# A change to a kernel

A Trainium2 kernel in Tile for eight cores. Each change is traced through the code before it is run; then its result is given, and at the end why.

## The inputs

From the reference program:

~~~python
D_MODEL = 1024
BATCH = 1
SEQ = 1024
DEPTH = 1
CTX_LEN = 256
GRID_W = 64
EPS = 1e-6
N_MOD = 6
A_WIDTH = D_MODEL
A_GROUPS = 8
A_GROUP_DIM = A_WIDTH // A_GROUPS
A_CHUNK = 128
B_HEADS = 4
B_DK = D_MODEL // 2 // B_HEADS
B_DV = D_MODEL // B_HEADS
B_QK_WIDTH = B_HEADS * B_DK
B_V_WIDTH = B_HEADS * B_DV
GATE_RANK = 16
GATE_TEMP = 16.0
GLA_CHUNK = 64
D_FF = ((8 * D_MODEL // 3 + 255) // 256) * 256
IN_SIZES = (A_WIDTH, A_WIDTH, B_QK_WIDTH, B_QK_WIDTH, B_V_WIDTH, B_V_WIDTH,
            GATE_RANK, GATE_RANK, D_MODEL, D_MODEL)
kernel_name = "hybrid_gmlp_gla_diffusion_block"
_first_inputs = setup_float32
_narrow_inputs = setup_float32
~~~

The reference program's inputs, by name, type and shape, before any split over the cores:

~~~text
x: bfloat16 [1, 1024, 1024]
c: bfloat16 [1, 1024]
ctx: bfloat16 [1, 256, 1024]
c_ctx: bfloat16 [1024]
w_ada: bfloat16 [1, 1024, 6144]
b_ada: bfloat16 [1, 6144]
norm1_g: bfloat16 [1, 1024]
w_in: bfloat16 [1, 1024, 7200]
ln_v_g: bfloat16 [1, 1024]
ln_v_b: bfloat16 [1, 1024]
w_spatial: bfloat16 [1, 8, 128, 128]
b_spatial: bfloat16 [1, 8, 128]
w_alpha_f: bfloat16 [1, 16, 512]
b_alpha_f: bfloat16 [1, 512]
w_alpha_b: bfloat16 [1, 16, 512]
b_alpha_b: bfloat16 [1, 512]
gla_norm_g: bfloat16 [1, 1024]
w_branch_a: bfloat16 [1, 1024, 1024]
w_branch_b: bfloat16 [1, 1024, 1024]
w_out: bfloat16 [1, 1024, 1024]
norm2_g: bfloat16 [1, 1024]
w_ffn_in: bfloat16 [1, 1024, 5632]
w_ffn_out: bfloat16 [1, 2816, 1024]
final_norm_g: bfloat16 [1024]
~~~

## The kernel

This version passes the check below. Parts that the changes do not touch are left out, as marked.

~~~python
from contextlib import ExitStack
from concourse import mybir
import concourse.bass as bass
BF = mybir.dt.bfloat16
F32 = mybir.dt.float32
AF = mybir.ActivationFunctionType
ALU = mybir.AluOpType
AX = mybir.AxisListType
ALL8 = ("core_a", "core_b", "hbm")
GROUPS = [list(range(8))]
EPS = 1e-6
N_LAT = 8
N_BLK = 10
def input_shard_spec():
    return {
        "x": (None, ALL8, None),
        "ctx": (None, ALL8, None),
        "c": (None, ALL8),
        "c_ctx": (ALL8,),
        "w_ada": (None, ALL8, None),
        "ln_v_g": (None, ALL8),
        "ln_v_b": (None, ALL8),
        "w_spatial": (None, ALL8, None, None),
        "b_spatial": (None, ALL8, None),
        "gla_norm_g": (None, ALL8),
    }
def kernel(tc, ins, outs):
    nc = tc.nc
    pid = nc.sync.partition_id()
    with (
        tc.sbuf_pool(name="const", bufs=1) as cp,
        tc.sbuf_pool(name="rot", bufs=2) as rp,
        tc.sbuf_pool(name="shared", bufs=1) as hp,
        tc.tile_pool(name="psum", bufs=1, space=bass.MemoryType.PSUM) as pp,
        tc.manual_schedule(),
        ExitStack() as stack,
        ExitStack() as stackb,
    ):
        wp = stack.enter_context(tc.sbuf_pool(name="phase1", bufs=1, reuse_waits="tile"))
        bp = stackb.enter_context(tc.sbuf_pool(name="phase1b", bufs=1, reuse_waits="tile"))
        def mm_ps(name="mm", dt=F32, shape=(128, 512)):
            return pp.tile(list(shape), dt, name=name, tag="mm", bufs=3)
        xt = cp.tile([128, 1024], BF, name="xt")
        ct = wp.tile([32, 1024], BF, name="ct", tag="qT")
        cc = cp.tile([128, 2], BF, name="cc")
        wada = bp.tile([128, 2048], BF, name="wada", tag="hck")
        wada2 = wp.tile([128, 4096], BF, name="wada2", tag="t8")
        vec = cp.tile([128, 128], BF, name="vec")
        walpha = cp.tile([33, 256], BF, name="walpha")
        walls = cp.tile([33, 4, 2, 128], BF, name="walls")
        ones = cp.tile([128, 128], BF, name="ones")
        warm = cp.tile([128, 1], BF, name="warm")
        nc.vector.memset(ones[:], 1.0)
        nc.sync.dma_start(out=cc[:, 0:1], in_=ins["c"][0].unsqueeze(1))
        nc.sync.dma_start(out=xt[:], in_=ins["x"][0])
        nc.scalar.dma_start(out=cc[:, 1:2], in_=ins["c_ctx"][:].unsqueeze(1))
        nc.scalar.dma_start(out=ct[:], in_=ins["ctx"][0])
        nc.sync.dma_start(out=wada[:], in_=ins["w_ada"][0][:, 0:2048])
        nc.scalar.activation(warm[:], ones[:, 0:1], AF.Tanh)
        nc.vector.memset(walls[:], 0.0)
        nc.vector.memset(walpha[:], 0.0)
        nc.vector.memset(vec[:], 0.0)
        wina = bp.tile([128, 8, 32], BF, name="wina")
        winv = bp.tile([128, 8, 384], BF, name="winv")
        winq = bp.tile([128, 8, 640], BF, name="winq")
        wv = ins["w_in"][0].rearrange("(k p) f -> p k f", p=128)
        hd = (pid // 2) * 128
        ow = pid * 128
        nc.sync.dma_start(out=wina[:], in_=wv[:, :, 5120:5152])
        nc.sync.dma_start(out=winv[:, :, 128:256], in_=wv[:, :, bass.ds(ow + 3072, 128)])
        nc.sync.dma_start(out=winv[:, :, 256:384], in_=wv[:, :, bass.ds(hd + 2560, 128)])
        nc.sync.dma_start(out=vec[0:8, :], in_=ins["norm1_g"][0].rearrange("(a b) -> a b", b=128))
        nc.sync.dma_start(out=vec[8:56, :], in_=ins["b_ada"][0].rearrange("(a b) -> a b", b=128))
        for d, (w, b) in enumerate((("w_alpha_f", "b_alpha_f"), ("w_alpha_b", "b_alpha_b"))):
            nc.sync.dma_start(out=walpha[16 * d:16 * d + 16, 128 * d:128 * d + 128], in_=ins[w][0][:, bass.ds(hd, 128)])
            nc.sync.dma_start(out=walpha[32:33, 128 * d:128 * d + 128], in_=ins[b][:, bass.ds(hd, 128)])
        lngb = cp.tile([128, 2, 128], BF, name="lngb")
        wsp = cp.tile([128, 128], BF, name="wsp")
        bsp = cp.tile([1, 128], BF, name="bsp")
        wbig = {}
        fgb = cp.tile([128, 1024], BF, name="fgb")
# ... lines 82 to 84 left out
        so = ins["w_ffn_out"][0].rearrange("(f p) c -> p f c", p=128)
        def load_wfi(pool, after=None):
            j = len(wfi)
            n = fsizes[j]
            t = pool.tile([128, 8, 2, n * 128], BF, name=f"wfi{j}", tag=f"wfi{j % 5}")
            if after is not None:
                nc.gpsimd.tensor_copy(t[0:1, 0, 0, 0:1], after)
            for two in range(2):
                for h in range(2):
                    nc.sync.dma_start(out=t[:, 4 * h:4 * h + 4, two, :],
                                      in_=si[:, 4 * h:4 * h + 4, two, 512 * j:512 * j + n * 128])
            wfi.append(t)
        def load_wfo():
            j = len(wfo)
            n = (8, 8, 6)[j]
            t = hp.tile([128, n, 1024], BF, name=f"wfo{j}", tag=("w_branch_a", "w_branch_b", "w_out")[j])
            for h in range(n // 2):
                nc.sync.dma_start(out=t[:, 2 * h:2 * h + 2, :], in_=so[:, 8 * j + 2 * h:8 * j + 2 * h + 2, :])
            wfo.append(t)
        def gated_loads(after):
            nc.gpsimd.tensor_copy(winv[0:1, 0, 0:1], after)
            nc.sync.dma_start(out=winv[:, :, 0:128], in_=wv[:, :, bass.ds(ow + 1024, 128)])
            for at, col in ((0, hd + 2048), (256, ow + 4096), (128, ow), (384, ow + 5152), (512, ow + 6176)):
                nc.sync.dma_start(out=winq[:, :, at:at + 128], in_=wv[:, :, bass.ds(col, 128)])
            nc.sync.dma_start(out=wada2[:], in_=ins["w_ada"][0][:, 2048:6144])
            nc.sync.dma_start(out=vec[56:64, :], in_=ins["norm2_g"][0].rearrange("(a b) -> a b", b=128))
            nc.sync.dma_start(out=vec[74:75, :], in_=ins["gla_norm_g"][:, :])
            nc.sync.dma_start(out=lngb[:, 0, :], in_=ins["ln_v_g"][0].partition_broadcast(128))
            nc.sync.dma_start(out=lngb[:, 1, :], in_=ins["ln_v_b"][0].partition_broadcast(128))
            nc.sync.dma_start(out=wsp[:], in_=ins["w_spatial"][0, 0])
            nc.sync.dma_start(out=bsp[:], in_=ins["b_spatial"][0])
            load_big("w_branch_a")
            load_big("w_branch_b")
            load_big("w_out")
        def load_big(nm, after=None):
                t = hp.tile([128, 8, 1024], BF, name=nm, tag=nm)
                src = ins[nm][0].rearrange("(k p) f -> p k f", p=128)
                if after is not None:
                    nc.gpsimd.tensor_copy(t[0:1, 0, 0:1], after)
                for h in range(4):
                    nc.sync.dma_start(out=t[:, 2 * h:2 * h + 2, :], in_=src[:, 2 * h:2 * h + 2, :])
                wbig[nm] = t
        ident = cp.tile([128, 128], BF, name="ident")
        masks = cp.tile([128, 2, 128], BF, name="masks")
        mcum = cp.tile([128, 2, 128], BF, name="mcum")
        msuf = cp.tile([128, 2, 128], BF, name="msuf")
        mtot = cp.tile([128, 3], BF, name="mtot")
        nhalf = cp.tile([128, 8], F32, name="nhalf")
        ssx = cp.tile([128, 2], F32, name="ssx")
        nc.vector.memset(nhalf[:], -0.5)
        nc.gpsimd.affine_select(out=ident[:], in_=ones[:], pattern=[[-1, 128]], compare_op=ALU.is_equal,
                                fill=0.0, base=0, channel_multiplier=1)
        nc.gpsimd.affine_select(out=masks[:, 0, :], in_=ones[:], pattern=[[1, 128]], compare_op=ALU.is_ge,
                                fill=0.0, base=0, channel_multiplier=-1)
        nc.gpsimd.affine_select(out=masks[:, 1, :], in_=ones[:], pattern=[[-1, 128]], compare_op=ALU.is_ge,
                                fill=0.0, base=0, channel_multiplier=1)
        for d, (w, b) in enumerate((("w_alpha_f", "b_alpha_f"), ("w_alpha_b", "b_alpha_b"))):
            nc.gpsimd.dma_start(out=walls[16 * d:16 * d + 16, :, d, :], in_=ins[w][0].rearrange("p (h c) -> p h c", h=4))
            nc.gpsimd.dma_start(out=walls[32:33, :, d, :], in_=ins[b].rearrange("p (h c) -> p h c", h=4))
        def powm(out, in_, scale):
            nc.vector.tensor_scalar(out, in_, scale, EPS, op0=ALU.mult, op1=ALU.add)
            nc.gpsimd.tensor_tensor(out, out, nhalf[0:out.shape[0], 0:out.shape[1]], ALU.pow)
        afab = wp.tile([33, 384], BF, name="afab")
        ada1 = cp.tile([128, 32], F32, name="ada1")
        ada1g = cp.tile([128, 8, 32], F32, name="ada1g")
        hcm = cp.tile([128, 8, 32], BF, name="hcm")
        hlm = wp.tile([128, 1024], BF, name="hlm", tag="e3")
        hc = bp.tile([128, 8, 256], BF, name="hc")
        hl = bp.tile([128, 8, 1024], BF, name="hl")
        vecT = cp.tile([128, 128], F32, name="vecT")
        scr = wp.tile([128, 1024], BF, name="scr", tag="e0")
        scrc = wp.tile([32, 1024], BF, name="scrc", tag="kkt")
        xn = wp.tile([128, 1024], BF, name="xn", tag="e1")
        cn = wp.tile([32, 1024], BF, name="cn", tag="e2")
        rsx = cp.tile([128, 2], F32, name="rsx")
        sil = cp.tile([128, 2], BF, name="sil")
        thc = cp.tile([128, 2], F32, name="thc")
        la = wp.tile([128, N_BLK, 2, 128], BF, name="la", tag="la")
        lao = wp.tile([128, 4, 2, 256], BF, name="lao", tag="attm")
        hom = wp.tile([128, 8, 128], BF, name="hom", tag="e1")
        with tc.collective(replica_groups=GROUPS, shared_outs=[ada1g[:], hc[:], hl[:], la[:, 2:10]], sems=5) as cl:
            nc.vector.memset(afab[32:33, :], 1.0)
            nc.scalar.activation(scr[:], xt[:], AF.Square, accum_out=ssx[:, 0:1])
            nc.scalar.activation(thc[:], cc[:], AF.Tanh, scale=0.5)
            nc.scalar.activation(warm[:], ones[:, 0:1], AF.Softplus)
            nc.vector.scalar_tensor_tensor(scrc[:], ct[:], 1.0, ct[:], op0=ALU.mult, op1=ALU.mult,
                                           accum_out=ssx[0:32, 1:2])
            powm(rsx[:, 0:1], ssx[:, 0:1], 1.0 / 1024)
            nc.vector.tensor_scalar(thc[:], thc[:], 0.5, 0.5, op0=ALU.mult, op1=ALU.add)
            nc.vector.tensor_tensor(sil[:], thc[:], cc[:], ALU.mult)
            powm(rsx[0:32, 1:2], ssx[0:32, 1:2], 1.0 / 1024)
            nc.vector.tensor_scalar(xn[:], xt[:], rsx[:, 0:1], None, op0=ALU.mult)
            nc.vector.tensor_scalar(cn[:], ct[:], rsx[0:32, 1:2], None, op0=ALU.mult)
            psa = mm_ps()
            for m in range(16):
                nc.tensor.matmul(psa[:, 2 * m:2 * m + 2], wada[:, m * 128:(m + 1) * 128], sil[:], start=True, stop=True)
            nc.vector.tensor_copy(ada1[:], psa[:, 0:32])
            n0 = cl.remote_dma_broadcast_einops(ada1g[:], ada1[:], remote_sem=cl.sems[0], repeat="R p f -> S p R f")
            psx = [pp.tile([128, 4, 128], BF, name=f"psx{i}", tag="mm", bufs=3) for i in range(2)]
            for k in range(8):
                nc.tensor.transpose(psx[k // 4][:, k % 4, :], xn[:, k * 128:(k + 1) * 128], ident[:])
            nc.vector.tensor_copy(hlm[:, 0:512], psx[0][:].rearrange("p k t -> p (k t)"))
            n2 = cl.remote_dma_broadcast_einops(hl[:, :, 0:512], hlm[:, 0:512], remote_sem=cl.sems[2],
                                                repeat="R p f -> S p R f")
            nc.scalar.activation(hlm[:, 512:1024], psx[1][:].rearrange("p k t -> p (k t)"), AF.Copy)
            psc = pp.tile([128, 8, 128], BF, name="psc", tag="tp", bufs=1)
            for k in range(8):
                nc.tensor.transpose(psc[:, k, 0:32], cn[:, k * 128:(k + 1) * 128], ident[0:32, 0:32])
            nc.vector.tensor_copy(hcm[:], psc[:, :, 0:32])
            n1 = cl.remote_dma_broadcast_einops(hc[:], hcm[:].rearrange("p k t -> p (k t)"), remote_sem=cl.sems[1],
                                                repeat="R p f -> S p R f")
            n3 = cl.remote_dma_broadcast_einops(hl[:, :, 512:1024], hlm[:, 512:1024], remote_sem=cl.sems[3],
                                                repeat="R p f -> S p R f")
            nc.vector.tensor_scalar(msuf[:], masks[:], -1.0, 1.0, op0=ALU.mult, op1=ALU.add)
            nc.vector.tensor_copy(mcum[:], masks[:])
            nc.vector.tensor_scalar(mcum[0:64, 0, :], masks[0:64, 0, :], 1.0, None, op0=ALU.subtract)
            nc.vector.tensor_scalar(mcum[64:128, 1, :], masks[64:128, 1, :], 1.0, None, op0=ALU.subtract)
            nc.vector.memset(mtot[:], 1.0)
            nc.vector.memset(mtot[64:128, 0:1], 0.0)
            nc.vector.memset(mtot[0:64, 2:3], 0.0)
            psv = pp.tile([128, 128], BF, name="psv", tag="mm", bufs=3)
            nc.tensor.transpose(psv[:, 0:64], vec[0:64, :], ident[0:64, 0:64])
            nc.vector.tensor_copy(vecT[:, 0:56], psv[:, 0:56])
            cl.wait_inc(cl.sems[0], n0, acquire=[ada1g[:]])
            am = cp.tile([128, 16, 2], F32, name="am")
            nc.vector.tensor_reduce(am[:].rearrange("p a b -> p (a b)"), ada1g[:].rearrange("p r f -> p f r"),
                                    AX.X, ALU.add)
            gs1 = cp.tile([128, 2, 8], F32, name="gs1")
            sh1 = cp.tile([128, 2, 8], F32, name="sh1")
            for v in range(2):
                nc.vector.scalar_tensor_tensor(gs1[:, v, :], am[:, 8:16, v], 1.0, vecT[:, 16:24], op0=ALU.add, op1=ALU.add)
                nc.vector.tensor_tensor(sh1[:, v, :], am[:, 0:8, v], vecT[:, 8:16], ALU.add)
            for v in range(2):
                nc.vector.tensor_tensor(gs1[:, v, :], gs1[:, v, :], vecT[:, 0:8], ALU.mult)
            hl4 = hl[:].rearrange("p r (k t) -> p r k t", k=8)
            def shift_scale(eng, o, src, v, k):
                if eng == 0:
                    nc.vector.tensor_scalar(o, src, gs1[:, v, k:k + 1], sh1[:, v, k:k + 1], op0=ALU.mult, op1=ALU.add)
                elif eng == 1:
                    nc.scalar.activation(o, src, AF.Identity, scale=gs1[:, v, k:k + 1], bias=sh1[:, v, k:k + 1])
                else:
                    nc.gpsimd.tensor_scalar(o, src, gs1[:, v, k:k + 1], sh1[:, v, k:k + 1], op0=ALU.mult, op1=ALU.add)
            def modulate(n, ks):
                for k in ks:
                    o = hl4[:, 4 * n:4 * n + 4, k, :]
                    shift_scale((0, 0, 1, 2)[k % 4], o, o, 0, k)
            for k in range(8):
                shift_scale((0, 0, 1, 0, 0, 1, 0, 2)[k], hom[:, k, :], hlm[:, k * 128:(k + 1) * 128], 0, k)
            ps = mm_ps()
            for k in range(8):
                nc.tensor.matmul(ps[0:32, 0:128], wina[:, k, :], hom[:, k, :], start=(k == 0), stop=(k == 7))
            nc.vector.tensor_copy(afab[0:32, 256:384], ps[0:32, 0:128])
            cl.wait_inc(cl.sems[2], n2, acquire=[hl[:, :, 0:512]])
            modulate(0, range(4))
            for hh in range(2):
                ps = mm_ps()
                nc.tensor.matmul(ps[:], afab[:, 256:384],
                                 walls[:, 2 * hh:2 * hh + 2, :, :].rearrange("p a b c -> p (a b c)"), start=True, stop=True)
                p3 = ps[:].rearrange("p (h c) -> p h c", h=2)
                nc.scalar.activation(lao[:, 2 * hh:2 * hh + 2, 0, :], p3, AF.Softplus, scale=-1.0)
                nc.gpsimd.tensor_copy(lao[:, 2 * hh:2 * hh + 2, 1, :], lao[:, 2 * hh:2 * hh + 2, 0, :])
            n4 = cl.remote_dma_broadcast_einops(la[:, 2:10].rearrange("p r d c -> p r (d c)"),
                                                lao[:].rearrange("p h j c -> p (h j) c"), remote_sem=cl.sems[4],
                                                rearrange="R P S F -> S P R F")
            gated_loads(gs1[0:1, 0, 0:1])
            cl.wait_inc(cl.sems[1], n1, acquire=[hc[:]])
            cl.wait_inc(cl.sems[3], n3, acquire=[hl[:, :, 512:1024]])
            cl.wait_inc(cl.sems[4], n4, acquire=[la[:, 2:10]])
        hck = bp.tile([128, 8, 256], BF, name="hck", tag="hck")
        hcv = hc[:].rearrange("p r (k t) -> p k r t", k=8)
        for k in range(8):
            shift_scale((0, 0, 1, 0, 0, 0, 1, 0)[k], hck[:, k, :].rearrange("p (r t) -> p r t", r=8), hcv[:, k], 1, k)
        modulate(1, range(4))
        modulate(0, range(4, 8))
        modulate(1, range(4, 8))
        attm2 = wp.tile([128, 2, 8, 128], BF, name="attm", tag="attm")
        attm = [attm2[:, d] for d in range(2)]
        for d in range(2):
            nc.gpsimd.memset(attm[d], 0.0)
        def proj(w, m, n):
            ps = mm_ps()
            o3 = ps[0:m, :].rearrange("p (r t) -> p r t", r=4)
            for k in range(8):
                nc.tensor.matmul(o3, w[:, k, :], hl4[:, 4 * n:4 * n + 4, k, :], start=(k == 0), stop=(k == 7))
            return ps[0:m, :]
        vk = wp.tile([128, 2, 256], BF, name="vk")
        vt = wp.tile([128, 8, 256], BF, name="vt")
        kT = wp.tile([128, 1024], BF, name="kT", tag="kT")
        qT = wp.tile([128, 1024], BF, name="qT", tag="qT")
        def zbank(b0):
            ps = pp.tile([128, 512], F32, name="z", tag="kk", bufs=2)
            for i in range(2):
                nc.tensor.matmul(ps[:, i * 256:(i + 1) * 256], afab[:, (b0 + i) * 128:(b0 + i + 1) * 128], walpha[:],
                                 start=True, stop=True)
            nc.scalar.activation(la[:, b0:b0 + 2, :, :].rearrange("p a b c -> p (a b c)"), ps[:], AF.Softplus, scale=-1.0)
        ps = mm_ps()
        for k in range(8):
            nc.tensor.matmul(ps[0:32, 0:256], wina[:, k, :], hck[:, k, :], start=(k == 0), stop=(k == 7))
        nc.vector.tensor_copy(afab[0:32, 0:256], ps[0:32, 0:256])
        ps = mm_ps()
        for b in range(2):
            for k in range(8):
                nc.tensor.matmul(ps[:, b * 256:(b + 1) * 256], hck[:, k, b * 128:(b + 1) * 128], winv[:, k, 128:384],
                                 start=(k == 0), stop=(k == 7))
        nc.vector.tensor_copy(vk[:].rearrange("p a b -> p (a b)"), ps[:])
        zbank(0)
        def proj_k(n):
            nc.vector.tensor_copy(kT[:, n * 512:(n + 1) * 512], proj(winv[:, :, 256:384], 128, n))
        def proj_v(p):
            ps = mm_ps()
            for r2 in range(2):
                for k in range(8):
                    nc.tensor.matmul(ps[:, r2 * 256:(r2 + 1) * 256], hl4[:, 2 * p + r2, k, :], winv[:, k, 0:256],
                                     start=(k == 0), stop=(k == 7))
            nc.vector.tensor_copy(vt[:, 2 * p:2 * p + 2, :].rearrange("p a b -> p (a b)"), ps[:])
        def vnat(b):
            return vk[:, b, 0:128] if b < 2 else vt[:, b - 2, 128:256]
        proj_k(0)
        proj_k(1)
        tot = pp.tile([128, 2, N_BLK, 2], F32, name="tot", tag="tp", bufs=1)
        for d in range(2):
            for b in range(N_BLK):
                nc.tensor.matmul(tot[:, d, b, :], la[:, b, d, :], mtot[:, d:d + 2], start=True, stop=True)
        ee = cp.tile([128, 2, N_BLK, 2], F32, name="ee")
        nc.scalar.activation(ee[:], tot[:], AF.Exp, scale=-1.0 / 16)
        kst = [wp.tile([128, N_BLK, 128], BF, name=f"kst{d}") for d in range(2)]
        kk = wp.tile([128, 8, 128], BF, name="kkt", tag="kkt")
        def k_state(b0, bn):
            for d in range(2):
                ps = mm_ps()
                o = ps[:, 0:bn * 128].rearrange("p (b c) -> p b c", b=bn)
                nc.tensor.matmul(o, msuf[:, d, :], la[:, b0:b0 + bn, d, :], start=True, stop=True)
                nc.scalar.activation(kst[d][:, b0:b0 + bn, :], o, AF.Exp, scale=-1.0 / 16)
                src = vk[:, :, 128:256] if b0 == 0 else kk[:, b0 - 2:b0 - 2 + bn, :]
                nc.vector.tensor_tensor(kst[d][:, b0:b0 + bn, :], kst[d][:, b0:b0 + bn, :], src, ALU.mult)
        k_state(0, 2)
        proj_v(0)
        ps = pp.tile([128, 8, 128], BF, name="pst", tag="tp", bufs=1)
        for b in range(8):
            nc.tensor.transpose(ps[:, b, :], kT[:, b * 128:(b + 1) * 128], ident[:])
        nc.vector.tensor_copy(kk[:], ps[:])
        k_state(2, 4)
# ... lines 327 to 329 left out
        sall2 = bp.tile([128, 2, 8, 128], BF, name="sall", tag="hck")
        sall = [sall2[:, d] for d in range(2)]
        tprev = [None, None]
        order = [list(range(10)), [1, 0] + list(range(9, 1, -1))]
        def gla_step(s):
            ps = pp.tile([128, 2, 128], F32, name="kk", tag="kk", bufs=2)
# ... lines 336 to 339 left out
            for d in range(2):
                b = order[d][s]
                if s >= 2:
                    mid = ee[:, d, b, d:d + 1]
                    nc.scalar.activation(sall[d][:, b - 2, :], tprev[d][:], AF.Copy, scale=mid)
                if s == 9:
                    continue
                t = rp.tile([128, 128], F32, name=f"T{d}", bufs=3)
                if s == 0:
                    nc.vector.tensor_copy(t[:], ps[:, d, :])
                else:
                    nc.vector.scalar_tensor_tensor(t[:], tprev[d][:], ee[:, d, b, 1 - d:2 - d], ps[:, d, :],
                                                   op0=ALU.mult, op1=ALU.add)
                tprev[d] = t
        qdec = [wp.tile([128, 1024], BF, name=f"qdec{d}", tag=f"e{d}") for d in range(2)]
        kinv = [wp.tile([128, 1024], BF, name=f"kinv{d}", tag=f"e{2 + d}") for d in range(2)]
        def decays(g):
            sl = slice(g * 512, (g + 1) * 512)
            for d in range(2):
                ps = mm_ps()
                for b in range(4):
                    nc.tensor.matmul(ps[:, b * 128:(b + 1) * 128], la[:, 2 + 4 * g + b, d, :], mcum[:, d, :],
                                     start=True, stop=True)
                nc.scalar.activation(qdec[d][:, sl], ps[:], AF.Exp, scale=-1.0 / 16)
                nc.scalar.activation(kinv[d][:, sl], ps[:], AF.Exp, scale=1.0 / 16)
                nc.vector.tensor_tensor(kinv[d][:, sl], kinv[d][:, sl], kT[:, sl], ALU.mult)
        def proj_q(n):
            sl = slice(n * 512, (n + 1) * 512)
            nc.vector.tensor_scalar(qT[:, sl], proj(winq[:, :, 0:128], 128, n), 128.0 ** -0.5, None, op0=ALU.mult)
            for d in range(2):
                nc.vector.tensor_tensor(qdec[d][:, sl], qdec[d][:, sl], qT[:, sl], ALU.mult)
        gv = wp.tile([128, 8, 128], BF, name="gv")
        bst = cp.tile([128, 8, 6], F32, name="bst")
        bstg = cp.tile([128, 8, 48], F32, name="bstg")
        ada2 = cp.tile([128, 32], F32, name="ada2")
        ada2g = cp.tile([128, 8, 32], F32, name="ada2g")
        wspT = cp.tile([128, 128], BF, name="wspT")
        A2A = "R P S F -> S P R F"
        def gla_att(d, g):
            ps = mm_ps()
            p3 = ps[:].rearrange("p (a b) -> p a b", a=4)
# ... lines 381 to 391 left out
        with tc.collective(replica_groups=GROUPS, shared_outs=[bstg[:], ada2g[:]], sems=2) as cl:
# ... lines 393 to 412 left out
            load_wfi(hp)
            cl.wait_inc(cl.sems[1], n2, acquire=[ada2g[:]])
            cl.wait_inc(cl.sems[0], n, acquire=[bstg[:]])
        late = wp.tile([128, 4, 1024], BF, name="late", tag="t8")
        uT, sr, th = late[:, 0, :], late[:, 1, :], late[:, 2, :]
        vln = late[:, 3, :].rearrange("p (r c) -> p r c", r=8)
        osq = th
        a2g = [wp.tile([128, 8, 128], BF, name=f"a2g{i}", tag=("kT", "la")[i]) for i in range(2)]
        a2a = wp.tile([128, 8, 128], BF, name="a2a", tag="qT")
        braw = wp.tile([128, 1024], BF, name="braw", tag="kkt")
        def proj_r(n):
            ps = proj(winq[:, :, 256:384], 128, n)
            sl = slice(n * 512, (n + 1) * 512)
            nc.scalar.activation(th[:, sl], ps, AF.Tanh, scale=0.5)
            nc.vector.scalar_tensor_tensor(sr[:, sl], th[:, sl], 1.0, ps, op0=ALU.add, op1=ALU.mult)
        def proj_u(n):
            nc.scalar.activation(uT[:, n * 512:(n + 1) * 512], proj(winq[:, :, 128:256], 128, n), AF.Gelu)
        def proj_g(gi, n):
            ps = proj(winq[:, :, 384 + gi * 128:512 + gi * 128], 128, n)
            nc.scalar.activation(a2g[gi][:, 4 * n:4 * n + 4, :], ps.rearrange("p (r t) -> p r t", r=4), AF.Sigmoid)
        def gla_o(g):
            po = pp.tile([128, 512], F32, name="po", tag="o", bufs=2)
# ... lines 435 to 449 left out
        pst = pp.tile([128, 8, 128], BF, name="pst2", tag="tp", bufs=1)
# ... lines 451 to 455 left out
        mv = cp.tile([128, 8, 2], F32, name="mv")
        rsv = cp.tile([128, 8], F32, name="rsv")
# ... lines 458 to 475 left out
        nmr = cp.tile([128, 8], F32, name="nmr")
# ... lines 477 to 483 left out
        ad = hp.tile([128, 8, 128], BF, name="ad")
        bd = hp.tile([128, 8, 128], BF, name="bd")
        gd = [hp.tile([128, 8, 128], BF, name=f"gd{i}") for i in range(2)]
        ssd = cp.tile([128, 8, 1], F32, name="ssd")
        sso = cp.tile([128, 8], F32, name="sso")
        bT = hp.tile([128, 8, 128], BF, name="bT")
        am2 = cp.tile([128, 32], F32, name="am2")
        gs2 = cp.tile([128, 8], F32, name="gs2")
        gb = [cp.tile([128, 1024], BF, name=f"gb{i}") for i in range(2)]
        def dgs(vals, c, tag="dg", bufs=4):
            dg = rp.tile([128, 4, 128], BF, name=tag, bufs=bufs)
            for m in range(4):
                nc.scalar.activation(dg[:, m, :], ident[:], AF.Copy, scale=vals[:, c + m:c + m + 1])
            return dg
        def row_ps(dg):
            ps = pp.tile([128, 512], F32, name="row", tag="kk", bufs=2)
            nc.tensor.matmul(ps[:], ones[:], dg[:].rearrange("p a b -> p (a b)"), start=True, stop=True)
            return ps
        def row_out(out, h, ps):
            nc.scalar.activation(out[:, h * 512:(h + 1) * 512], ps[:], AF.Copy)
        with tc.collective(replica_groups=GROUPS, shared_outs=[bd[:], ssd[:], ad[:], gd[0][:], gd[1][:]], sems=5) as cl:
# ... lines 505 to 532 left out
            nc.vector.scalar_tensor_tensor(gs2[:], am2[:, 16:24], 1.0, vecT[:, 56:64], op0=ALU.add, op1=ALU.mult)
            cl.wait_inc(cl.sems[0], ns, acquire=[ssd[:]])
            rso = cp.tile([128, 4], F32, name="rso")
            s3 = ssd[:].rearrange("p (h two) o -> p h (two o)", two=2)
            nc.vector.tensor_tensor(rso[:].unsqueeze(2), s3[:, :, 0:1], s3[:, :, 1:2], ALU.add)
            powm(rso[:], rso[:], 1.0 / 256)
            diag = rp.tile([128, 4, 128], BF, name="dg", bufs=4)
# ... lines 540 to 542 left out
            ng1 = cl.remote_dma_broadcast_einops(gd[1][:], a2g[1][:], remote_sem=cl.sems[4], rearrange=A2A)
            cl.wait_inc(cl.sems[1], nb, acquire=[bd[:]])
            cl.wait_inc(cl.sems[2], na, acquire=[ad[:]])
            cl.wait_inc(cl.sems[3], ng0, acquire=[gd[0][:]])
            cl.wait_inc(cl.sems[4], ng1, acquire=[gd[1][:]])
        stackb.close()
        stack.close()
        p2 = stack.enter_context(tc.sbuf_pool(name="phase2", bufs=1, reuse_waits="tile"))
        wp = p2
        yT = wp.tile([128, 8, 128], BF, name="yT")
        ty = wp.tile([128, 8, 128], BF, name="ty", tag="m1")
        def branch(w, src, gate, out, g):
            ps = mm_ps()
            for m in range(4):
                mc = slice((4 * g + m) * 128, (4 * g + m + 1) * 128)
                for k in range(8):
                    nc.tensor.matmul(ps[:, m * 128:(m + 1) * 128], w[:, k, mc], src[:, k, :],
                                     start=(k == 0), stop=(k == 7))
            gl = slice(4 * g, 4 * g + 4)
            nc.vector.tensor_tensor(out[:, gl, :], ps[:].rearrange("p (m t) -> p m t", m=4), gate[:, gl, :], ALU.mult)
        load_wfi(p2, after=am2[0:1, 0:1])
# ... lines 564 to 575 left out
        gs2r = wp.tile([128, 1024], BF, name="gs2r")
# ... lines 577 to 588 left out
        x1 = wp.tile([128, 1024], F32, name="x1")
        scr2 = wp.tile([128, 512], BF, name="scr2")
        ss2 = cp.tile([128, 4], F32, name="ss2")
        def residual(out, ps, sl, gate, res, name):
            t = p2.tile([128, 512], F32, name="tres", bufs=2)
            w = sl.stop - sl.start
            nc.vector.tensor_tensor(t[:, 0:w], ps, gate[:, sl], ALU.mult)
            nc.vector.tensor_tensor(out[:, sl], t[:, 0:w], res[:, sl], ALU.add)
        xg = wp.tile([128, 1024], BF, name="xg", tag="m1")
        r2 = cp.tile([128, 2], F32, name="r2")
        h2 = wp.tile([128, 8, 128], BF, name="h2", tag="m0")
        for i, (c0, c1) in enumerate(((0, 512), (512, 896), (896, 1024))):
            sl = slice(c0, c1)
            po = pp.tile([128, 512], F32, name="po2", tag="o", bufs=2)
# ... lines 603 to 607 left out
        pst = [pp.tile([128, 4, 128], F32, name=f"psh{i}", tag="mm", bufs=3) for i in range(2)]
# ... lines 609 to 615 left out
        dgr = rp.tile([128, 128], BF, name="dgr", bufs=1)
# ... lines 617 to 625 left out
        mid = wp.tile([128, 22, 128], BF, name="mid")
        for j in range(6):
            n = fsizes[j]
            pg = mm_ps()
            pa = pp.tile([128, 512], F32, name="pa", tag="o", bufs=2)
# ... lines 631 to 641 left out
            sg = p2.tile([128, 512], BF, name="sg", bufs=2)
# ... lines 643 to 646 left out
        xo = wp.tile([128, 1024], BF, name="xo")
        ss3 = cp.tile([128, 5], F32, name="ss3")
        parts = ((0, 384), (384, 704), (704, 928), (928, 1024))
        pall = p2.tile([128, 8, 1024], BF, name="pall", tag="wfi2")
        r3 = cp.tile([128, 1], F32, name="r3")
        r3g = cp.tile([128, 8, 1], F32, name="r3g")
        with tc.collective(replica_groups=GROUPS, shared_outs=[pall[:], r3g[:]], sems=5) as cl:
            ns = []
            for i, (c0, c1) in enumerate(parts):
                sl = slice(c0, c1)
                po = pp.tile([128, 512], F32, name="acc", tag="kk", bufs=2)
# ... lines 658 to 671 left out
            for i, (c0, c1) in enumerate(parts):
                cl.wait_inc(cl.sems[i], ns[i], acquire=[pall[:, :, c0:c1]])
            cl.wait_inc(cl.sems[4], n, acquire=[r3g[:]])
        ov = outs[0][0].rearrange("(r p) f -> p r f", p=128)
        for r in range(8):
# ... lines 677 to 684 left out
~~~

## The check

Each version is built for the chip and then run in the instruction-level simulator with its race detector on. The run must end, and the outputs must be finite and agree with the reference within bounds. A version can fail by a data race, a semaphore race, a deadlock, NaN or inf, wrong values, a read of memory that it has not written, or a refusal by the build. The simulator fills memory that was never written with NaN and refuses most reads of bytes that still belong to an earlier tile. Tile gives a tile its slot at its first write; tiles of one tag take their slots in the order in which the code first writes them, while other ready work may be reordered; a deadlock over slots is found when the kernel is built. The race detector takes semaphore waits and drains, with what follows from them, as order. Queue order serves between TensorE's matmuls and transposes, except in the row-tile case below; on another engine it does not order a compute instruction's write after an earlier compute instruction's read, whatever the distance. It also counts as data races, when nothing orders them, two engines on one PSUM bank and 32-partition quadrant, reads included; two matmuls from different row tiles of one tiling mode into one bank and quadrant; and two Pool instructions in which different Q7 cores both read or both write the same 16 partitions, the cores being counted from each operand's start partition. A wait on an engine's compute instruction covers its earlier compute instructions. Most reads of SBUF or PSUM bytes last written under another tensor's name are refused, padding included.

## Change 1, to the kernel above

~~~diff
--- before.py
+++ after.py
@@ -66,11 +66,10 @@
         wv = ins["w_in"][0].rearrange("(k p) f -> p k f", p=128)
         hd = (pid // 2) * 128
         ow = pid * 128
-        nc.sync.dma_start(out=wina[:], in_=wv[:, :, 5120:5152])
-        nc.sync.dma_start(out=winv[:, :, 128:256], in_=wv[:, :, bass.ds(ow + 3072, 128)])
-        nc.sync.dma_start(out=winv[:, :, 256:384], in_=wv[:, :, bass.ds(hd + 2560, 128)])
         nc.sync.dma_start(out=vec[0:8, :], in_=ins["norm1_g"][0].rearrange("(a b) -> a b", b=128))
         nc.sync.dma_start(out=vec[8:56, :], in_=ins["b_ada"][0].rearrange("(a b) -> a b", b=128))
+        nc.sync.dma_start(out=wina[:], in_=wv[:, :, 5120:5152])
+        nc.sync.dma_start(out=winv[:, :, 256:384], in_=wv[:, :, bass.ds(hd + 2560, 128)])
         for d, (w, b) in enumerate((("w_alpha_f", "b_alpha_f"), ("w_alpha_b", "b_alpha_b"))):
             nc.sync.dma_start(out=walpha[16 * d:16 * d + 16, 128 * d:128 * d + 128], in_=ins[w][0][:, bass.ds(hd, 128)])
             nc.sync.dma_start(out=walpha[32:33, 128 * d:128 * d + 128], in_=ins[b][:, bass.ds(hd, 128)])
@@ -102,7 +101,8 @@
                 nc.sync.dma_start(out=t[:, 2 * h:2 * h + 2, :], in_=so[:, 8 * j + 2 * h:8 * j + 2 * h + 2, :])
             wfo.append(t)
         def gated_loads(after):
-            nc.gpsimd.tensor_copy(winv[0:1, 0, 0:1], after)
+            nc.gpsimd.tensor_copy(winv[0:1, 0, 128:129], after)
+            nc.sync.dma_start(out=winv[:, :, 128:256], in_=wv[:, :, bass.ds(ow + 3072, 128)])
             nc.sync.dma_start(out=winv[:, :, 0:128], in_=wv[:, :, bass.ds(ow + 1024, 128)])
             for at, col in ((0, hd + 2048), (256, ow + 4096), (128, ow), (384, ow + 5152), (512, ow + 6176)):
                 nc.sync.dma_start(out=winq[:, :, at:at + 128], in_=wv[:, :, bass.ds(col, 128)])
@@ -132,6 +132,7 @@
         nhalf = cp.tile([128, 8], F32, name="nhalf")
         ssx = cp.tile([128, 2], F32, name="ssx")
         nc.vector.memset(nhalf[:], -0.5)
+        nc.vector.memset(ssx[:], 1.0)
         nc.gpsimd.affine_select(out=ident[:], in_=ones[:], pattern=[[-1, 128]], compare_op=ALU.is_equal,
                                 fill=0.0, base=0, channel_multiplier=1)
         nc.gpsimd.affine_select(out=masks[:, 0, :], in_=ones[:], pattern=[[1, 128]], compare_op=ALU.is_ge,
@@ -150,7 +151,8 @@
         hcm = cp.tile([128, 8, 32], BF, name="hcm")
         hlm = wp.tile([128, 1024], BF, name="hlm", tag="e3")
         hc = bp.tile([128, 8, 256], BF, name="hc")
-        hl = bp.tile([128, 8, 1024], BF, name="hl")
+        hlr = hp.tile([128, 8, 1024], BF, name="hlr", tag="w_branch_a")
+        hl4 = bp.tile([128, 8, 8, 128], BF, name="hl")
         vecT = cp.tile([128, 128], F32, name="vecT")
         scr = wp.tile([128, 1024], BF, name="scr", tag="e0")
         scrc = wp.tile([32, 1024], BF, name="scrc", tag="kkt")
@@ -162,46 +164,41 @@
         la = wp.tile([128, N_BLK, 2, 128], BF, name="la", tag="la")
         lao = wp.tile([128, 4, 2, 256], BF, name="lao", tag="attm")
         hom = wp.tile([128, 8, 128], BF, name="hom", tag="e1")
-        with tc.collective(replica_groups=GROUPS, shared_outs=[ada1g[:], hc[:], hl[:], la[:, 2:10]], sems=5) as cl:
+        with tc.collective(replica_groups=GROUPS, shared_outs=[ada1g[:], hc[:], hlr[:], la[:, 2:10]], sems=5) as cl:
             nc.vector.memset(afab[32:33, :], 1.0)
             nc.scalar.activation(scr[:], xt[:], AF.Square, accum_out=ssx[:, 0:1])
             nc.scalar.activation(thc[:], cc[:], AF.Tanh, scale=0.5)
             nc.scalar.activation(warm[:], ones[:, 0:1], AF.Softplus)
             nc.vector.scalar_tensor_tensor(scrc[:], ct[:], 1.0, ct[:], op0=ALU.mult, op1=ALU.mult,
                                            accum_out=ssx[0:32, 1:2])
-            powm(rsx[:, 0:1], ssx[:, 0:1], 1.0 / 1024)
             nc.vector.tensor_scalar(thc[:], thc[:], 0.5, 0.5, op0=ALU.mult, op1=ALU.add)
+            powm(rsx[:], ssx[:], 1.0 / 1024)
             nc.vector.tensor_tensor(sil[:], thc[:], cc[:], ALU.mult)
-            powm(rsx[0:32, 1:2], ssx[0:32, 1:2], 1.0 / 1024)
+            nc.vector.tensor_scalar(cn[:], ct[:], rsx[0:32, 1:2], None, op0=ALU.mult)
             nc.vector.tensor_scalar(xn[:], xt[:], rsx[:, 0:1], None, op0=ALU.mult)
-            nc.vector.tensor_scalar(cn[:], ct[:], rsx[0:32, 1:2], None, op0=ALU.mult)
             psa = mm_ps()
             for m in range(16):
                 nc.tensor.matmul(psa[:, 2 * m:2 * m + 2], wada[:, m * 128:(m + 1) * 128], sil[:], start=True, stop=True)
-            nc.vector.tensor_copy(ada1[:], psa[:, 0:32])
+            nc.scalar.activation(ada1[:], psa[:, 0:32], AF.Copy)
             n0 = cl.remote_dma_broadcast_einops(ada1g[:], ada1[:], remote_sem=cl.sems[0], repeat="R p f -> S p R f")
-            psx = [pp.tile([128, 4, 128], BF, name=f"psx{i}", tag="mm", bufs=3) for i in range(2)]
-            for k in range(8):
-                nc.tensor.transpose(psx[k // 4][:, k % 4, :], xn[:, k * 128:(k + 1) * 128], ident[:])
-            nc.vector.tensor_copy(hlm[:, 0:512], psx[0][:].rearrange("p k t -> p (k t)"))
-            n2 = cl.remote_dma_broadcast_einops(hl[:, :, 0:512], hlm[:, 0:512], remote_sem=cl.sems[2],
-                                                repeat="R p f -> S p R f")
-            nc.scalar.activation(hlm[:, 512:1024], psx[1][:].rearrange("p k t -> p (k t)"), AF.Copy)
             psc = pp.tile([128, 8, 128], BF, name="psc", tag="tp", bufs=1)
             for k in range(8):
                 nc.tensor.transpose(psc[:, k, 0:32], cn[:, k * 128:(k + 1) * 128], ident[0:32, 0:32])
             nc.vector.tensor_copy(hcm[:], psc[:, :, 0:32])
             n1 = cl.remote_dma_broadcast_einops(hc[:], hcm[:].rearrange("p k t -> p (k t)"), remote_sem=cl.sems[1],
                                                 repeat="R p f -> S p R f")
-            n3 = cl.remote_dma_broadcast_einops(hl[:, :, 512:1024], hlm[:, 512:1024], remote_sem=cl.sems[3],
+            psx = [pp.tile([128, 4, 128], BF, name=f"psx{i}", tag="mm", bufs=3) for i in range(2)]
+            for k in range(8):
+                nc.tensor.transpose(psx[k // 4][:, k % 4, :], xn[:, k * 128:(k + 1) * 128], ident[:])
+            hlm4 = hlm[:].rearrange("p (h k t) -> p h k t", h=2, k=8)
+            for h in range(2):
+                px = [psx[i][:, :, h * 64:h * 64 + 64] for i in range(2)]
+                nc.vector.tensor_copy(hlm4[:, h, 0:4, :], px[0])
+                nc.scalar.activation(hlm4[:, h, 4:8, :], px[1], AF.Copy)
+            n2 = cl.remote_dma_broadcast_einops(hlr[:, :, 0:512], hlm[:, 0:512], remote_sem=cl.sems[2],
                                                 repeat="R p f -> S p R f")
-            nc.vector.tensor_scalar(msuf[:], masks[:], -1.0, 1.0, op0=ALU.mult, op1=ALU.add)
-            nc.vector.tensor_copy(mcum[:], masks[:])
-            nc.vector.tensor_scalar(mcum[0:64, 0, :], masks[0:64, 0, :], 1.0, None, op0=ALU.subtract)
-            nc.vector.tensor_scalar(mcum[64:128, 1, :], masks[64:128, 1, :], 1.0, None, op0=ALU.subtract)
-            nc.vector.memset(mtot[:], 1.0)
-            nc.vector.memset(mtot[64:128, 0:1], 0.0)
-            nc.vector.memset(mtot[0:64, 2:3], 0.0)
+            n3 = cl.remote_dma_broadcast_einops(hlr[:, :, 512:1024], hlm[:, 512:1024], remote_sem=cl.sems[3],
+                                                repeat="R p f -> S p R f")
             psv = pp.tile([128, 128], BF, name="psv", tag="mm", bufs=3)
             nc.tensor.transpose(psv[:, 0:64], vec[0:64, :], ident[0:64, 0:64])
             nc.vector.tensor_copy(vecT[:, 0:56], psv[:, 0:56])
@@ -216,7 +213,7 @@
                 nc.vector.tensor_tensor(sh1[:, v, :], am[:, 0:8, v], vecT[:, 8:16], ALU.add)
             for v in range(2):
                 nc.vector.tensor_tensor(gs1[:, v, :], gs1[:, v, :], vecT[:, 0:8], ALU.mult)
-            hl4 = hl[:].rearrange("p r (k t) -> p r k t", k=8)
+            hlr5 = hlr[:].rearrange("p r (h k t) -> p r h k t", h=2, k=8)
             def shift_scale(eng, o, src, v, k):
                 if eng == 0:
                     nc.vector.tensor_scalar(o, src, gs1[:, v, k:k + 1], sh1[:, v, k:k + 1], op0=ALU.mult, op1=ALU.add)
@@ -224,18 +221,23 @@
                     nc.scalar.activation(o, src, AF.Identity, scale=gs1[:, v, k:k + 1], bias=sh1[:, v, k:k + 1])
                 else:
                     nc.gpsimd.tensor_scalar(o, src, gs1[:, v, k:k + 1], sh1[:, v, k:k + 1], op0=ALU.mult, op1=ALU.add)
-            def modulate(n, ks):
-                for k in ks:
-                    o = hl4[:, 4 * n:4 * n + 4, k, :]
-                    shift_scale((0, 0, 1, 2)[k % 4], o, o, 0, k)
-            for k in range(8):
-                shift_scale((0, 0, 1, 0, 0, 1, 0, 2)[k], hom[:, k, :], hlm[:, k * 128:(k + 1) * 128], 0, k)
+            def modulate(h, engs):
+                for k in range(8):
+                    shift_scale(engs[k], hl4[:, :, k, h * 64:h * 64 + 64], hlr5[:, :, h, k, :], 0, k)
+            for k in range(8):
+                shift_scale((0, 0, 1, 0, 0, 1, 0, 2)[k], hom[:, k, :].rearrange("p (h t) -> p h t", h=2),
+                            hlm4[:, :, k, :], 0, k)
             ps = mm_ps()
             for k in range(8):
                 nc.tensor.matmul(ps[0:32, 0:128], wina[:, k, :], hom[:, k, :], start=(k == 0), stop=(k == 7))
             nc.vector.tensor_copy(afab[0:32, 256:384], ps[0:32, 0:128])
-            cl.wait_inc(cl.sems[2], n2, acquire=[hl[:, :, 0:512]])
-            modulate(0, range(4))
+            cl.wait_inc(cl.sems[1], n1, acquire=[hc[:]])
+            hck = bp.tile([128, 8, 256], BF, name="hck", tag="hck")
+            hcv = hc[:].rearrange("p r (k t) -> p k r t", k=8)
+            def mod_ctx(k, eng):
+                shift_scale(eng, hck[:, k, :].rearrange("p (r t) -> p r t", r=8), hcv[:, k], 1, k)
+            for k, e in ((0, 0), (1, 0), (2, 1), (3, 0), (4, 0), (5, 2), (6, 0), (7, 0)):
+                mod_ctx(k, e)
             for hh in range(2):
                 ps = mm_ps()
                 nc.tensor.matmul(ps[:], afab[:, 256:384],
@@ -247,27 +249,38 @@
                                                 lao[:].rearrange("p h j c -> p (h j) c"), remote_sem=cl.sems[4],
                                                 rearrange="R P S F -> S P R F")
             gated_loads(gs1[0:1, 0, 0:1])
-            cl.wait_inc(cl.sems[1], n1, acquire=[hc[:]])
-            cl.wait_inc(cl.sems[3], n3, acquire=[hl[:, :, 512:1024]])
+            ps = mm_ps()
+            for k in range(8):
+                nc.tensor.matmul(ps[0:32, 0:256], wina[:, k, :], hck[:, k, :], start=(k == 0), stop=(k == 7))
+            nc.vector.tensor_copy(afab[0:32, 0:256], ps[0:32, 0:256])
+            vk = wp.tile([128, 2, 256], BF, name="vk")
+            def proj_ctx(at):
+                ps = mm_ps()
+                for b in range(2):
+                    for k in range(8):
+                        nc.tensor.matmul(ps[:, b * 128:(b + 1) * 128], hck[:, k, b * 128:(b + 1) * 128],
+                                         winv[:, k, 128 + at:256 + at], start=(k == 0), stop=(k == 7))
+                nc.vector.tensor_copy(vk[:, :, at:at + 128], ps[:, 0:256].rearrange("p (a b) -> p a b", a=2))
+            proj_ctx(128)
+            nc.vector.tensor_scalar(msuf[:], masks[:], -1.0, 1.0, op0=ALU.mult, op1=ALU.add)
+            nc.vector.tensor_copy(mcum[:], masks[:])
+            nc.vector.tensor_scalar(mcum[0:64, 0, :], masks[0:64, 0, :], 1.0, None, op0=ALU.subtract)
+            nc.vector.tensor_scalar(mcum[64:128, 1, :], masks[64:128, 1, :], 1.0, None, op0=ALU.subtract)
+            nc.vector.memset(mtot[:], 1.0)
+            nc.vector.memset(mtot[64:128, 0:1], 0.0)
+            nc.vector.memset(mtot[0:64, 2:3], 0.0)
+            cl.wait_inc(cl.sems[2], n2, acquire=[hlr[:, :, 0:512]])
+            modulate(0, (0, 0, 1, 0, 0, 1, 0, 0))
+            cl.wait_inc(cl.sems[3], n3, acquire=[hlr[:, :, 512:1024]])
             cl.wait_inc(cl.sems[4], n4, acquire=[la[:, 2:10]])
-        hck = bp.tile([128, 8, 256], BF, name="hck", tag="hck")
-        hcv = hc[:].rearrange("p r (k t) -> p k r t", k=8)
-        for k in range(8):
-            shift_scale((0, 0, 1, 0, 0, 0, 1, 0)[k], hck[:, k, :].rearrange("p (r t) -> p r t", r=8), hcv[:, k], 1, k)
-        modulate(1, range(4))
-        modulate(0, range(4, 8))
-        modulate(1, range(4, 8))
         attm2 = wp.tile([128, 2, 8, 128], BF, name="attm", tag="attm")
         attm = [attm2[:, d] for d in range(2)]
-        for d in range(2):
-            nc.gpsimd.memset(attm[d], 0.0)
         def proj(w, m, n):
             ps = mm_ps()
             o3 = ps[0:m, :].rearrange("p (r t) -> p r t", r=4)
             for k in range(8):
                 nc.tensor.matmul(o3, w[:, k, :], hl4[:, 4 * n:4 * n + 4, k, :], start=(k == 0), stop=(k == 7))
             return ps[0:m, :]
-        vk = wp.tile([128, 2, 256], BF, name="vk")
         vt = wp.tile([128, 8, 256], BF, name="vt")
         kT = wp.tile([128, 1024], BF, name="kT", tag="kT")
         qT = wp.tile([128, 1024], BF, name="qT", tag="qT")
@@ -277,19 +290,13 @@
                 nc.tensor.matmul(ps[:, i * 256:(i + 1) * 256], afab[:, (b0 + i) * 128:(b0 + i + 1) * 128], walpha[:],
                                  start=True, stop=True)
             nc.scalar.activation(la[:, b0:b0 + 2, :, :].rearrange("p a b c -> p (a b c)"), ps[:], AF.Softplus, scale=-1.0)
-        ps = mm_ps()
-        for k in range(8):
-            nc.tensor.matmul(ps[0:32, 0:256], wina[:, k, :], hck[:, k, :], start=(k == 0), stop=(k == 7))
-        nc.vector.tensor_copy(afab[0:32, 0:256], ps[0:32, 0:256])
-        ps = mm_ps()
-        for b in range(2):
-            for k in range(8):
-                nc.tensor.matmul(ps[:, b * 256:(b + 1) * 256], hck[:, k, b * 128:(b + 1) * 128], winv[:, k, 128:384],
-                                 start=(k == 0), stop=(k == 7))
-        nc.vector.tensor_copy(vk[:].rearrange("p a b -> p (a b)"), ps[:])
         zbank(0)
-        def proj_k(n):
-            nc.vector.tensor_copy(kT[:, n * 512:(n + 1) * 512], proj(winv[:, :, 256:384], 128, n))
+        def proj_k(h):
+            ps = mm_ps()
+            p3 = ps[:].rearrange("p (r t) -> p r t", r=8)
+            for k in range(8):
+                nc.tensor.matmul(p3, winv[:, k, 256:384], hl4[:, :, k, h * 64:h * 64 + 64], start=(k == 0), stop=(k == 7))
+            nc.vector.tensor_copy(kT[:].rearrange("p (r h t) -> p r h t", r=8, h=2)[:, :, h, :], p3)
         def proj_v(p):
             ps = mm_ps()
             for r2 in range(2):
@@ -300,7 +307,11 @@
         def vnat(b):
             return vk[:, b, 0:128] if b < 2 else vt[:, b - 2, 128:256]
         proj_k(0)
+        modulate(1, (0, 0, 1, 0, 0, 1, 0, 2))
+        for d in range(2):
+            nc.gpsimd.memset(attm[d], 0.0)
         proj_k(1)
+        proj_ctx(0)
         tot = pp.tile([128, 2, N_BLK, 2], F32, name="tot", tag="tp", bufs=1)
         for d in range(2):
             for b in range(N_BLK):
~~~

### Trace

1. Hunks in order.
 - Loads: `vec` loads move ahead of `wina`. The `winv[:, :, 128:256]` load moves into `gated_loads`, and the gate copy now writes `winv[0:1, 0, 128:129]`.
 - `ssx` gains a memset.
 - `hl` splits into `hlr` (pool `hp`, tag `w_branch_a`) and `hl4` (pool `bp`).
 - In the collective: one `powm` over both columns; `ada1` copied by ScalarE; `psc` before `psx`; `hlm` stored as (half, k, 64 tokens); the mask arithmetic moves later.
 - `modulate` goes from `hlr5` to `hl4` by token halves; `hck`, `vk` and the context projections other than `proj_ctx(0)` move into the collective.
 - `sems[1]` is waited on before `sems[2]`; `proj_k` works by halves; `modulate(1)` stays after the collective, now following `proj_k(0)`; `proj_ctx(0)` comes last.

2. Statistics. Could `powm(rsx[:], ssx[:], ...)` read unwritten rows? Column 1 is written only on partitions 0 to 31 by the accumulator, but `nc.vector.memset(ssx[:], 1.0)` fills all 128 rows first. The exponent is `nhalf[0:128, 0:2]`, memset to -0.5. `cn` reads rows 0 to 31 only. All bytes are defined.

3. PSUM order. In tag `mm` (three slots) the order stays `psa`, `psx0`, `psx1`, `psv`; `psc` is in `tp`. `psx[0]` is read only by VectorE and `psx[1]` only by ScalarE. These are separate tiles, and PSUM tiles are padded to a bank, so the two readers do not share a bank. The Trainium skill's PSUM page says even two reads on one bank and quadrant collide; separate banks avoid that here.

4. Layout of halves. For h=0, `hlm4[:, 0, 0:4, :]` takes [128,4,64] from `psx0`, and `hlm4[:, 0, 4:8, :]` takes it from `psx1`. That fills `hlm` columns 0 to 511, which is what `n2` sends; h=1 fills 512 to 1023 for `n3`. `hlr5[:, :, h, k, :]` and `hl4[:, :, k, h*64:h*64+64]` are both [128,8,64]. For k=0, k=4 and k=7 the columns are h*512 + k*64, matching. `hom[:, k, :]` splits as (h t), [128,2,64], matching `hlm4[:, :, k, :]`.

5. `proj_k(h)`: output [128,8,64] is 512 fp32, one bank. The copy puts rank r, half h at kT column r*128+h*64, the token order used by later transposes. `proj_k(0)` needs only `modulate(0)`; `proj_v` and `proj_k(1)` come after `modulate(1)`. The values agree.

6. Context. `proj_ctx(128)` reads `winv` columns 256:384 (k, loaded early) into `vk[:, :, 128:256]`. `proj_ctx(0)` reads 128:256 (v) into `vk[:, :, 0:128]`. These are the same positions as the old 128:384 product. Groups b=0 and b=1 run one after the other, so the second `start` clearing the bank's bits harms no open sum.

7. `hck` takes the slot of `wada` (tag `hck`). The last reads of `wada` are the 16 matmuls into `psa`, earlier in code. `sall` takes it next, after `proj_ctx(0)`. `hom` after `xn` (tag `e1`) is also in order. `attm` after `lao` waits on the `n4` send, as its memset still follows it in code.

8. Semaphores. Each of `sems[0..4]` has one broadcast and one wait. Sends 0 to 3 all precede the wait on `sems[1]`, and `n4` depends only on local data, so no core-to-core circle arises from the new wait order. Removed waits: none, only moved.

9. Gated loads. `winv[0:1, 0, 128:129]` is written by GpSimd, then overwritten by the DMA to 128:256, a tracked overlap. The load of 0:128 loses its own data gate but sits behind that DMA on the sync queue. Nothing writes 0:128 otherwise.

10. Now the slot of `hlr`. `hp` has `bufs=1`, so tag `w_branch_a` has one slot: 8*1024*2 = 16384 bytes for either tile. First writer: the remote broadcasts into `hlr`. Second writer: `load_big("w_branch_a")`, whose `t = hp.tile([128, 8, 1024], BF, name=nm, tag=nm)` is filled by DMAs on `nc.sync`. Where does it stand? Inside `gated_loads(gs1[0:1, 0, 0:1])`, called before `cl.wait_inc(cl.sems[2], ...)`, `modulate(0, ...)`, `cl.wait_inc(cl.sems[3], ...)` and the end of the collective.

11. Which reads of `hlr` remain at that point? All of them: 8 in `modulate(0)` and 8 in `modulate(1)`, the latter outside the collective and behind `proj_k(0)`. So the first write of `w_branch_a` needs a slot whose release depends on 16 reads written after it.

12. Can those reads go ahead? The build is under `tc.manual_schedule()`, where the written order is the intended one. If taken in that order, the load waits for `modulate(1)` while `modulate(1)` stands behind the load, and the slot cycle closes. If only the sync queue stalls, VectorE, ScalarE and GpSimd could still reach `modulate(1)`, provided neither `wait_inc` nor the collective's close needs the sync queue. The printed lines do not name that engine, and the Trainium skill does not say. No line closes the question.

13. Is there a precedent in the code? Same-tag successors `hck`, `sall`, `hom`, `kk`, `qT` and `late` are all placed after the visible reads of their predecessors. `w_branch_a` after `hlr` is the only printed pair with a successor written before its predecessor's reads. In the earlier version this load had a fresh slot, so its early place was harmless.

14. Remaining: `modulate` engine picks are legal, with SBUF operands on all three engines. ScalarE's copy of `psa` to fp32 SBUF is legal. Space does not grow: `hlr` borrows an existing slot and `hl4` equals old `hl`. The left-out lines are not guessed at.

15. Weighing: values, banks and semaphores close. The one open place is the single `w_branch_a` slot, asked for by a load written ahead of every read of `hlr`, including reads beyond the collective's end. The likeliest result is a slot deadlock found at the build; a pass remains possible if the other engines can run ahead of the stalled sync queue.

Verdict before the run: it deadlocks (chance of passing: 37 in 100).

### Result

The version passed the check.

## Why change 1 passed

A near version was refused by the build:

~~~text
AssertionError: matmul: the stationary operand (lhsT) lowers to [[8192, 128], [512, 2], [1, 64]], which must be a [K, M] pattern with exactly one free dimension (got 3 dims including the partition dim); slice or rearrange lhsT so its free dims merge (the compiler back end: "RHS AP can only have one free dimension")
~~~

From that version to this one (the hunks that bear on the fault; 4 others are left out):

~~~diff
--- before.py
+++ after.py
@@ -152,5 +152,6 @@
         hlm = wp.tile([128, 1024], BF, name="hlm", tag="e3")
         hc = bp.tile([128, 8, 256], BF, name="hc")
-        hl = bp.tile([128, 8, 1024], BF, name="hl")
+        hlr = hp.tile([128, 8, 1024], BF, name="hlr", tag="w_branch_a")
+        hl4 = bp.tile([128, 8, 8, 128], BF, name="hl")
         vecT = cp.tile([128, 128], F32, name="vecT")
         scr = wp.tile([128, 1024], BF, name="scr", tag="e0")
@@ -213,5 +214,5 @@
             for v in range(2):
                 nc.vector.tensor_tensor(gs1[:, v, :], gs1[:, v, :], vecT[:, 0:8], ALU.mult)
-            hl5 = hl[:].rearrange("p r (h k t) -> p r h k t", h=2, k=8)
+            hlr5 = hlr[:].rearrange("p r (h k t) -> p r h k t", h=2, k=8)
             def shift_scale(eng, o, src, v, k):
                 if eng == 0:
@@ -223,6 +224,5 @@
             def modulate(h, engs):
                 for k in range(8):
-                    o = hl5[:, :, h, k, :]
-                    shift_scale(engs[k], o, o, 0, k)
+                    shift_scale(engs[k], hl4[:, :, k, h * 64:h * 64 + 64], hlr5[:, :, h, k, :], 0, k)
             for k in range(8):
                 shift_scale((0, 0, 1, 0, 0, 1, 0, 2)[k], hom[:, k, :].rearrange("p (h t) -> p h t", h=2),
@@ -296,5 +296,5 @@
             p3 = ps[:].rearrange("p (r t) -> p r t", r=8)
             for k in range(8):
-                nc.tensor.matmul(p3, winv[:, k, 256:384], hl5[:, :, h, k, :], start=(k == 0), stop=(k == 7))
+                nc.tensor.matmul(p3, winv[:, k, 256:384], hl4[:, :, k, h * 64:h * 64 + 64], start=(k == 0), stop=(k == 7))
             nc.vector.tensor_copy(kT[:].rearrange("p (r h t) -> p r h t", r=8, h=2)[:, :, h, :], p3)
         def proj_v(p):
@@ -302,5 +302,5 @@
             for r2 in range(2):
                 for k in range(8):
-                    nc.tensor.matmul(ps[:, r2 * 256:(r2 + 1) * 256], hl5[:, 2 * p + r2, :, k, :], winv[:, k, 0:256],
+                    nc.tensor.matmul(ps[:, r2 * 256:(r2 + 1) * 256], hl4[:, 2 * p + r2, k, :], winv[:, k, 0:256],
                                      start=(k == 0), stop=(k == 7))
             nc.vector.tensor_copy(vt[:, 2 * p:2 * p + 2, :].rearrange("p a b -> p (a b)"), ps[:])
~~~

The place most easily broken was the operand of `proj_v`. Tokens now travel as two halves, so in `hlr` one rank's 128 tokens for a given k lie as two runs of 64, 512 elements apart. The near version used the received buffer directly, there still named `hl`: `hl5[:, 2 * p + r2, :, k, :]` as `lhsT`, which is the pattern `[[8192, 128], [512, 2], [1, 64]]` that the build refused. The rule comes from the message: a stationary operand has exactly one free dimension.

Here `modulate` writes its result out of place, from `hlr5[:, :, h, k, :]` into `hl4[:, :, k, h * 64:h * 64 + 64]`. The halves become adjacent, and `hl4[:, 2 * p + r2, k, :]` is one run of 128. `proj_k` keeps a two-dimensional free pattern, but as the moving operand.

The extra buffer borrows the `w_branch_a` slot. The refill is issued on `nc.sync`, while its 16 pending reads run on VectorE, ScalarE and GpSimd. `wait_inc` executes nothing by default, so it holds no engine. In the printed lines, the sync-queue loads that those reads and the work ahead of them need are issued before that load, among them `wada` and `vec` for `gs1` and `sh1`, `wina` and `walpha` for the context work, and `winv[:, :, 256:384]` for `proj_k(0)`. Hence the stalled load closes no cycle. The near version kept `hl` in `bp`, so its run says nothing about this slot.

On a chip. No chip run of this version is shown, and a pass in the simulator leaves that open.

The trace in hindsight. Step 12 went wrong. It took "the load waits for `modulate(1)` while `modulate(1)` stands behind the load" as an open possibility, which treats written order as one queue, and treated `wait_inc` as something that might need the stalled queue. `load_big` with `after=None` writes first through `nc.sync.dma_start`, and `shift_scale` uses only `nc.vector`, `nc.scalar` and `nc.gpsimd`. `wait_inc` by default merely declares a count and executes nothing.

Step 13 then counted the lack of a precedent as evidence, and step 15 ranked a deadlock first without naming an instruction that waits on the load and is also needed by the reads.

Step 5 ended "The values agree" without examining `hl4[:, 2 * p + r2, k, :]` as a stationary operand. That was the legality question behind the new buffer. The strides of `hl4` show one free dimension. Steps 10 and 11 counted the slot and its reads correctly. Step 8 was false in saying that `n4` depends only on local data: `lao` comes from `hom`, which uses `gs1` and `sh1`, and these come from `ada1g`, gathered from all cores. Its conclusion still holds, because the send `n0` needs no data from the other cores and is written before every `wait_inc`.

To carry over. When a buffer borrows a slot whose next load is written before the buffer's reads, list what shares that load's queue and whether any read needs it. When a layout is split, check that each matmul's stationary slice still has one free dimension.
